# Route stage: one half of the one-hot tiles moves to the Scalar engine, low-part splitting of the later weight tiles moves from GpSimd to Vector, gathers run freely, and one more free pair is added

A Trainium2 kernel in raw Bass, reviewed for correctness before it was run.

## The reference

~~~python
import jax, jax.numpy as jnp
from jax import lax
import numpy as np
D_MODEL = 2048
BATCH = 1
SEQ = 512
DEPTH = 1
NORM_EPS = 1e-6
SSD_D_INNER = D_MODEL
SSD_HEAD_DIM = 64
SSD_N_HEADS = SSD_D_INNER // SSD_HEAD_DIM
SSD_D_STATE = 128
SSD_N_GROUPS = 8
SSD_CONV_WIDTH = 4
SSD_CONV_DIM = SSD_D_INNER + 2 * SSD_N_GROUPS * SSD_D_STATE
SSD_CHUNK = 128
HG_D = D_MODEL
HG_N_HEADS = 16
HG_K_DIM = HG_D // HG_N_HEADS
HG_V_DIM = HG_D // HG_N_HEADS
HG_KEY_TOTAL = HG_N_HEADS * HG_K_DIM
HG_VAL_TOTAL = HG_N_HEADS * HG_V_DIM
HG_CHUNK = 64
PEER_HEADS = 8
PEER_N_KEYS = 128
PEER_N_EXPERTS = PEER_N_KEYS * PEER_N_KEYS
PEER_TOPK = 16
PEER_D_QUERY = 256
PEER_D_HALF = PEER_D_QUERY // 2
PEER_TOKEN_BLOCK = 128
IN_SIZES = (SSD_D_INNER, SSD_CONV_DIM, SSD_N_HEADS, HG_KEY_TOTAL, HG_KEY_TOTAL, HG_VAL_TOTAL, HG_D, D_MODEL, D_MODEL)
IN_DIM = SSD_D_INNER + SSD_CONV_DIM + SSD_N_HEADS + 2 * HG_KEY_TOTAL + HG_VAL_TOTAL + HG_D + 2 * D_MODEL
kernel_name = 'hybrid_ssd_hgrn2_peer_block'
def _rms(x32):
    return x32 * lax.rsqrt(jnp.mean(jnp.square(x32), axis=-1, keepdims=True) + NORM_EPS)
def rmsnorm(x, w):
    return (_rms(x.astype(jnp.float32)) * w.astype(jnp.float32)).astype(x.dtype)
def group_rmsnorm(y32, w, groups):
    shp = y32.shape
    yg = _rms(y32.reshape(shp[:-1] + (groups, shp[-1] // groups)))
    return yg.reshape(shp) * w.astype(jnp.float32)
def causal_dwconv(u, w, b):
    k, ch = w.shape
    out = lax.conv_general_dilated(u, w[:, None, :], window_strides=(1,), padding=[(k - 1, 0)],
                                   dimension_numbers=('NWC', 'WIO', 'NWC'), feature_group_count=ch)
    return out + b
def segsum(a):
    t = a.shape[-1]
    aa = jnp.broadcast_to(a[..., :, None], a.shape + (t,))
    aa = jnp.where(jnp.tril(jnp.ones((t, t), dtype=bool), -1), aa, 0.0)
    cs = jnp.cumsum(aa, axis=-2)
    return jnp.where(jnp.tril(jnp.ones((t, t), dtype=bool), 0), cs, -jnp.inf)
def ssd_chunked(xdt, adt, bmat, cmat):
    b, l, h, p = xdt.shape
    g, n = bmat.shape[2], bmat.shape[3]
    r = h // g
    c, s = l // SSD_CHUNK, SSD_CHUNK
    xc = xdt.astype(jnp.float32).reshape(b, c, s, g, r, p)
    bc = bmat.astype(jnp.float32).reshape(b, c, s, g, n)
    cc = cmat.astype(jnp.float32).reshape(b, c, s, g, n)
    ac = adt.astype(jnp.float32).reshape(b, c, s, g, r).transpose(0, 3, 4, 1, 2)
    a_cum = jnp.cumsum(ac, axis=-1)
    lmat = jnp.exp(segsum(ac))
    cb = jnp.einsum('bclgn,bcsgn->bgcls', cc, bc)
    y_diag = jnp.einsum('bgrcls,bcsgrp->bclgrp', cb[:, :, None] * lmat, xc)
    decay_states = jnp.exp(a_cum[..., -1:] - a_cum)
    states = jnp.einsum('bcsgn,bgrcs,bcsgrp->bcgrpn', bc, decay_states, xc)
    states = jnp.concatenate([jnp.zeros_like(states[:, :1]), states], axis=1)
    chunk_decay = jnp.exp(segsum(jnp.pad(a_cum[..., -1], ((0, 0), (0, 0), (0, 0), (1, 0)))))
    states = jnp.einsum('bgrzc,bcgrpn->bzgrpn', chunk_decay, states)[:, :-1]
    y_off = jnp.einsum('bclgn,bcgrpn,bgrcl->bclgrp', cc, states, jnp.exp(a_cum))
    return (y_diag + y_off).reshape(b, l, h, p)
def hgrn2_chunked(q, k, v, log_f):
    b, l, h, dk = q.shape
    dv = v.shape[-1]
    c = l // HG_CHUNK
    def to_chunks(a):
        return a.astype(jnp.float32).reshape(b, c, HG_CHUNK, h, a.shape[-1]).transpose(1, 0, 3, 2, 4)
    causal = jnp.tril(jnp.ones((HG_CHUNK, HG_CHUNK), dtype=bool))[:, :, None]
    def step(state, inp):
        qc, kc, vc, gc = inp
        bcum = jnp.cumsum(gc, axis=2)
        diff = bcum[:, :, :, None, :] - bcum[:, :, None, :, :]
        decay = jnp.exp(jnp.where(causal, diff, -jnp.inf))
        scores = jnp.einsum('bhtk,bhsk,bhtsk->bhts', qc, kc, decay)
        o = (jnp.einsum('bhts,bhsv->bhtv', scores, vc)
             + jnp.einsum('bhtk,bhkv->bhtv', qc * jnp.exp(bcum), state))
        b_end = bcum[:, :, -1:, :]
        state = (jnp.exp(b_end[:, :, 0, :, None]) * state
                 + jnp.einsum('bhsk,bhsv->bhkv', kc * jnp.exp(b_end - bcum), vc))
        return state, o
    s0 = jnp.zeros((b, h, dk, dv), jnp.float32)
    _, o = lax.scan(step, s0, (to_chunks(q), to_chunks(k), to_chunks(v), to_chunks(log_f)))
    return o.transpose(1, 0, 3, 2, 4).reshape(b, l, h, dv)
def mixing_block(h, w_in, conv_w, conv_b, dt_bias, a_log, d_skip, ssd_norm_w, lb, hg_norm_w,
                 w_ssd_br, w_hg_br, w_out):
    bsz, seq, _ = h.shape
    f32 = jnp.float32
    split_at = [int(v) for v in np.cumsum(IN_SIZES)[:-1]]
    z, xbc, dt_raw, hq, hf, hi, hg, gate_s, gate_h = jnp.split(h @ w_in, split_at, axis=-1)
    xbc = jax.nn.silu(causal_dwconv(xbc, conv_w, conv_b))
    xs, bm, cm = jnp.split(xbc, [SSD_D_INNER, SSD_D_INNER + SSD_N_GROUPS * SSD_D_STATE], axis=-1)
    xs = xs.astype(f32).reshape(bsz, seq, SSD_N_HEADS, SSD_HEAD_DIM)
    bm = bm.reshape(bsz, seq, SSD_N_GROUPS, SSD_D_STATE)
    cm = cm.reshape(bsz, seq, SSD_N_GROUPS, SSD_D_STATE)
    dt = jax.nn.softplus(dt_raw.astype(f32) + dt_bias.astype(f32))
    a = -jnp.exp(a_log.astype(f32))
    y = ssd_chunked(xs * dt[..., None], a * dt, bm, cm) + d_skip.astype(f32)[:, None] * xs
    y = y.reshape(bsz, seq, SSD_D_INNER) * jax.nn.silu(z.astype(f32))
    y_ssd = group_rmsnorm(y, ssd_norm_w, SSD_N_GROUPS).astype(h.dtype)
    qh = jax.nn.silu(hq.astype(f32)).reshape(bsz, seq, HG_N_HEADS, HG_K_DIM)
    f = lb + (1.0 - lb) * jax.nn.sigmoid(hf.astype(f32))
    kh = (1.0 - f).reshape(bsz, seq, HG_N_HEADS, HG_K_DIM)
    log_f = jnp.log(f).reshape(bsz, seq, HG_N_HEADS, HG_K_DIM)
    vh = hi.reshape(bsz, seq, HG_N_HEADS, HG_V_DIM)
    o = hgrn2_chunked(qh, kh, vh, log_f)
    o = _rms(o) * hg_norm_w.astype(f32) * jax.nn.silu(hg.astype(f32).reshape(bsz, seq, HG_N_HEADS, HG_V_DIM))
    y_hg = o.reshape(bsz, seq, HG_D).astype(h.dtype)
    mix = jax.nn.sigmoid(gate_s) * (y_ssd @ w_ssd_br) + jax.nn.sigmoid(gate_h) * (y_hg @ w_hg_br)
    return mix @ w_out
def peer_ffn(h, w_q, sub_keys, u, v):
    bsz, seq, d = h.shape
    t = bsz * seq
    hf = h.reshape(t, d)
    q = (hf @ w_q).reshape(t, PEER_HEADS, 2, PEER_D_HALF)
    s = jnp.einsum('thpd,hpkd->thpk', q, sub_keys).astype(jnp.float32)
    s1, i1 = lax.top_k(s[:, :, 0], PEER_TOPK)
    s2, i2 = lax.top_k(s[:, :, 1], PEER_TOPK)
    kk = PEER_TOPK * PEER_TOPK
    cand_s = (s1[..., :, None] + s2[..., None, :]).reshape(t, PEER_HEADS, kk)
    cand_i = (i1[..., :, None] * PEER_N_KEYS + i2[..., None, :]).reshape(t, PEER_HEADS, kk)
    top_s, pos = lax.top_k(cand_s, PEER_TOPK)
    idx = jnp.take_along_axis(cand_i, pos, axis=-1)
    gate = jax.nn.softmax(top_s, axis=-1).astype(h.dtype)
    nb = t // PEER_TOKEN_BLOCK
    hk = PEER_HEADS * PEER_TOPK
    xb = hf.reshape(nb, PEER_TOKEN_BLOCK, d)
    ib = idx.reshape(nb, PEER_TOKEN_BLOCK, hk)
    gb = gate.reshape(nb, PEER_TOKEN_BLOCK, hk)
    def expert_block(args):
        xt, it, gt = args
        act = jax.nn.gelu(jnp.einsum('td,tkd->tk', xt, jnp.take(u, it, axis=0)), approximate=False)
        return jnp.einsum('tk,tkd->td', gt * act, jnp.take(v, it, axis=0))
    out = lax.map(expert_block, (xb, ib, gb))
    return out.reshape(bsz, seq, d)
def setup_inputs(seed: int = 0) -> dict:
    key = jax.random.key(seed)
    ks = jax.random.split(key, 24)
    f32 = jnp.float32
    nrm = lambda k, shp, sc: jax.random.normal(k, shp, f32) * sc
    dt0 = jnp.exp(jax.random.uniform(ks[5], (DEPTH, SSD_N_HEADS), f32, np.log(1e-3), np.log(1e-1)))
    return {
        'x': jax.random.normal(ks[0], (BATCH, SEQ, D_MODEL), f32),
        'norm_mix_w': 1.0 + nrm(ks[1], (DEPTH, D_MODEL), 0.02),
        'w_in': nrm(ks[2], (DEPTH, D_MODEL, IN_DIM), D_MODEL ** -0.5),
        'ssd_conv_w': nrm(ks[3], (DEPTH, SSD_CONV_WIDTH, SSD_CONV_DIM), SSD_CONV_WIDTH ** -0.5),
        'ssd_conv_b': nrm(ks[4], (DEPTH, SSD_CONV_DIM), 0.02),
        'ssd_dt_bias': dt0 + jnp.log(-jnp.expm1(-dt0)),
        'ssd_a_log': jnp.log(jax.random.uniform(ks[6], (DEPTH, SSD_N_HEADS), f32, 1.0, 16.0)),
        'ssd_d': 1.0 + nrm(ks[7], (DEPTH, SSD_N_HEADS), 0.1),
        'ssd_norm_w': 1.0 + nrm(ks[8], (DEPTH, SSD_D_INNER), 0.02),
        'hg_lb': nrm(ks[9], (DEPTH + 1, HG_KEY_TOTAL), 0.1),
        'hg_norm_w': 1.0 + nrm(ks[10], (DEPTH, HG_V_DIM), 0.02),
        'w_ssd_br': nrm(ks[11], (DEPTH, SSD_D_INNER, D_MODEL), SSD_D_INNER ** -0.5),
        'w_hg_br': nrm(ks[12], (DEPTH, HG_D, D_MODEL), HG_D ** -0.5),
        'w_out': nrm(ks[13], (DEPTH, D_MODEL, D_MODEL), D_MODEL ** -0.5),
        'norm_ffn_w': 1.0 + nrm(ks[14], (DEPTH, D_MODEL), 0.02),
        'peer_w_q': nrm(ks[15], (DEPTH, D_MODEL, PEER_HEADS * PEER_D_QUERY), D_MODEL ** -0.5),
        'peer_sub_keys': nrm(ks[16], (DEPTH, PEER_HEADS, 2, PEER_N_KEYS, PEER_D_HALF), PEER_D_HALF ** -0.5),
        'peer_u': nrm(ks[17], (DEPTH, PEER_N_EXPERTS, D_MODEL), D_MODEL ** -0.5),
        'peer_v': nrm(ks[18], (DEPTH, PEER_N_EXPERTS, D_MODEL), PEER_HEADS ** -0.5),
        'final_norm_w': 1.0 + nrm(ks[19], (D_MODEL,), 0.02),
    }
def reference(x, norm_mix_w, w_in, ssd_conv_w, ssd_conv_b, ssd_dt_bias, ssd_a_log, ssd_d, ssd_norm_w,
              hg_lb, hg_norm_w, w_ssd_br, w_hg_br, w_out, norm_ffn_w, peer_w_q, peer_sub_keys,
              peer_u, peer_v, final_norm_w):
    lb_all = jnp.cumsum(jax.nn.softmax(hg_lb.astype(jnp.float32), axis=0), axis=0)
    for layer in range(DEPTH):
        h = rmsnorm(x, norm_mix_w[layer])
        x = x + mixing_block(h, w_in[layer], ssd_conv_w[layer], ssd_conv_b[layer], ssd_dt_bias[layer],
                             ssd_a_log[layer], ssd_d[layer], ssd_norm_w[layer], lb_all[layer],
                             hg_norm_w[layer], w_ssd_br[layer], w_hg_br[layer], w_out[layer])
        h = rmsnorm(x, norm_ffn_w[layer])
        x = x + peer_ffn(h, peer_w_q[layer], peer_sub_keys[layer], peer_u[layer], peer_v[layer])
    return rmsnorm(x, final_norm_w)
_drawn_inputs = setup_inputs
def setup_inputs(seed=0):
    import zlib
    import numpy as np
    out = dict(_drawn_inputs(seed))
    spreads = {}
    factors = {'ssd_norm_w': 31.002,
     'hg_lb': 5.271,
     'hg_norm_w': 44.831,
     'final_norm_w': 24.684,
     'norm_ffn_w': 16.513}
    for name, (base, spread) in spreads.items():
        noise = np.random.default_rng([zlib.crc32(name.encode()), seed]).standard_normal(out[name].shape)
        drawn = base * np.exp(spread * noise) if base else spread * noise
        out[name] = __import__('jax').numpy.asarray(drawn.astype(out[name].dtype))
    for name, factor in factors.items():
        out[name] = (out[name] * factor).astype(out[name].dtype)
    return out
~~~

## The kernel before

This version passed the check below.

Parts that the change does not touch are left out, as marked.

~~~python
from contextlib import ExitStack, contextmanager
import numpy as np
import concourse.bass as bass
from concourse import mybir
F32 = mybir.dt.float32
F32R = mybir.dt.float32r
U32 = mybir.dt.uint32
ALU = mybir.AluOpType
ACT = mybir.ActivationFunctionType
AX_X = mybir.AxisListType.X
EXP_LN_SET = "natural_log_exp_and_others"
EXP_TANH_SET = "exp_and_others"
P = 128
T = 512
D = 2048
KT = D // P
CH = 128
NC = T // CH
EPS = 1e-6
SSD_GROUPS = 8
SSD_HEADS = 32
HPG = SSD_HEADS // SSD_GROUPS
HD = 64
SSD_TILES = 6
CONV = 4
HG_HEADS = 16
HG_TILES = 4
LEVELS = 7
HALVES = [CH >> (l + 1) for l in range(LEVELS)]
PEER_HEADS = 8
KEYS = 128
TOPK = 16
GT = 32
HK = PEER_HEADS * TOPK
PIECE = 4
OWN = CH
REST = T - OWN
NEG = -3.0e38
# ... lines 39 to 56 left out
def semaphores(nc, stage):
    with ExitStack() as ctx:
        made = []
        def sem(name):
            made.append(ctx.enter_context(nc.semaphore(f"{stage}_{name}")))
# ... lines 62 to 68 left out
class Ring:
    def __init__(self, nc, ctx):
        sb = lambda n, dt: ctx.enter_context(nc.sbuf_tensor(f"ring_{n}", [P, 2, D], dt))
        sem = lambda n: ctx.enter_context(nc.semaphore(f"ring_{n}"))
# ... lines 73 to 111 left out
def norm_stage(nc, name, src, weight, work, ones, eps, load=None, split=None, store=None, ring=None,
               first_tiles=None, keep=None, mean=None):
    with ExitStack() as ctx:
# ... lines 115 to 117 left out
        if mean is None:
            mean = ctx.enter_context(nc.psum_tensor(f"{name}_mean", [P, T], F32))
        rstd = ctx.enter_context(nc.sbuf_tensor(f"{name}_rstd", [P, T], F32))
# ... lines 121 to 124 left out
        QUARTER = KT // 4
# ... lines 126 to 200 left out
def ssd_stage(nc, dram, ring, h, const, y_out, following):
    G = SSD_GROUPS
    with ExitStack() as ctx:
        sb = lambda n, s, dt=F32: ctx.enter_context(nc.sbuf_tensor(f"sb_ssd_{n}", s, dt))
        ps = lambda n, s: ctx.enter_context(nc.psum_tensor(f"ssd_{n}", s, F32))
# ... lines 206 to 441 left out
        def _(dve):
# ... lines 443 to 496 left out
            def make_steps(p, c):
                for steps, part in ((steps_high, adt_high[:].bitcast(F32)), (steps_low, adt[:])):
                    ins = v.tensor_tensor(steps[:], const["upto"].unsqueeze(1).to_broadcast([P, HPG, CH]),
                                          part[:, c, ds(HPG * p, HPG)].unsqueeze(2).to_broadcast([P, HPG, CH]),
                                          ALU.mult)
                ins.then_inc(steps_ready, 1)
            def next_state(p, c):
                dve.wait_ge(b_done, NC * p + c + 1)
# ... lines 505 to 524 left out
            def body(u, proj, comp, fin):
                p, f = u - 1, u - 2
                for s in range(SSD_TILES):
                    if s == 0:
                        if fin:
                            dve.wait_ge(b_done, NC * f + NC)
                            for t in range(2):
                                ins = v.scalar_tensor_tensor(y[:, t], act_in[:, t], d_col[:, ds(2 * f + t, 1)],
                                                             ps_y[t][:], ALU.mult, ALU.add)
                            ins.then_inc(y_read, 1)
                            dve.wait_ge(y_read, f + 2)
                            v.tensor_tensor(y[:], y[:], act_in[:, 4:6], ALU.mult).then_inc(gated, 1)
# ... lines 537 to 548 left out
                    if s == 1:
# ... lines 550 to 554 left out
                        if fin:
                            dve.wait_ge(rooted, f + 2)
                            dve.wait_ge(y_stored, 32 * f + 32)
                            for t in range(2):
                                ins = v.scalar_tensor_tensor(y_norm[:, t], y[:, t], norm_w[:, ds(2 * f + t, 1)],
                                                             rstd[:], ALU.mult, ALU.mult)
                            ins.then_inc(y_ready, 1)
                    if s == 2:
                        if comp:
# ... lines 564 to 594 left out
def hg_stage(nc, dram, ring, h, const, y_out, following):
    H = HG_HEADS
    L7, L8, LK, LQ = LEVELS, LEVELS + 1, LEVELS + 2, LEVELS + 3
    with ExitStack() as ctx:
        sb = lambda n, s, dt=F32: ctx.enter_context(nc.sbuf_tensor(f"sb_hg_{n}", s, dt))
        ps = lambda n, s: ctx.enter_context(nc.psum_tensor(f"hg_{n}", s, F32))
# ... lines 601 to 653 left out
        FIRST_EXP = 5
        @block.sync
        def _(sp):
# ... lines 657 to 661 left out
            def store(p):
                sp.wait_ge(o_ready, p + 2)
                sp.dma_start(one(y_out[ds(p, 1)]), o_norm[:]).then_inc(o_stored, 16)
            for n in range(HG_TILES, 3 * HG_TILES):
                load_tile(sp, ring, n % 2, dram["w_hg"][n], n)
# ... lines 667 to 677 left out
        def _(act):
            chain = Chain(act, act_done)
            nc.scalar.preload_act_table_set(EXP_LN_SET)
            act.wait_ge(lb_step, 1)
            nc.scalar.activation(lb_in[:], lb_in[:], ACT.Exp).then_inc(lb_step, 1)
            def body(u, proj, comp, fin):
                p, e = u - 1, u - 2
# ... lines 685 to 690 left out
                if fin:
                    act.wait_ge(summed, e + 1)
                    chain.after(nc.scalar.activation(rstd[:], ps_k[:], ACT.Ln, bias=eps4[:], scale=1.0 / P))
                    nc.scalar.activation(ps_k[:], rstd[:], ACT.Exp, scale=-0.5).then_inc(rooted, 1)
                if proj:
                    act.wait_ge(ring.used, ring.base + HG_TILES * u + 3)
                    act.wait_ge(lev_ready, u + 1)
                    nc.scalar.activation(f[:], acc[0][:], ACT.Exp, scale=-1.0).then_inc(f_exp, 1)
                    next_high(1)
                    act.wait_ge(f_ready, u + 1)
                    nc.scalar.activation(b[:], f[:], ACT.Ln).then_inc(f_log, 1)
                    nc.scalar.preload_act_table_set(EXP_TANH_SET)
                    act.wait_ge(ring.used, ring.base + HG_TILES * u + 4)
                    nc.scalar.activation(sg[:], acc[1][:], ACT.Tanh, scale=0.5).then_inc(q_tanh, 1)
                    next_high(2)
                    act.wait_ge(lev_diff, 2 * u + 1)
                    nc.scalar.activation(lev[:, 0:FIRST_EXP], lev[:, 0:FIRST_EXP], ACT.Exp).then_inc(lev_exp, 1)
                    act.wait_ge(lev_diff, 2 * u + 2)
                    nc.scalar.activation(lev[:, FIRST_EXP:LK], lev[:, FIRST_EXP:LK], ACT.Exp).then_inc(lev_exp, 1)
                    act.wait_ge(lev_exp, 2 * u + 2)
                    if comp:
# ... lines 712 to 717 left out
                if proj:
                    next_high(3)
                    act.wait_ge(ring.used, ring.base + HG_TILES * u + 6)
                    act.wait_ge(acc_read, HG_TILES * u + 4)
                    nc.scalar.activation(sg[:], acc[1][:], ACT.Tanh, scale=0.5).then_inc(g_tanh, 1)
            body(0, True, False, False)
            body(1, True, True, False)
# ... lines 725 to 731 left out
        def _(pe):
# ... lines 733 to 757 left out
            def body(u, proj, comp, fin):
                p, e = u - 1, u - 2
                def half(s, i):
# ... lines 761 to 763 left out
                    if i == 0:
                        pe.wait_ge(ring.low_ready, ring.base + n + 1)
                        pe.wait_ge(acc_read, n + 1)
                    last = product(nc, acc[s % 2][:], ring.high[:, s % 2], ring.low[:, s % 2], h[0], h[1],
# ... lines 768 to 771 left out
                if fin:
                    pe.wait_ge(squared, e + 1)
                    nc.tensor.matmul(ps_k[:], const["ones"], o_sq[:], start=True, stop=True).then_inc(summed, 1)
                if comp:
                    pe.wait_ge(lev_ready, p + 2)
# ... lines 777 to 807 left out
        def _(dve):
# ... lines 809 to 820 left out
            vec.tensor_tensor(lb_in[:], lb_in[:], lb_max[:].unsqueeze(1).to_broadcast([P, 2, KT]),
                              ALU.subtract).then_inc(lb_step, 1)
            dve.wait_ge(lb_step, 2)
            chain.after(vec.tensor_tensor(lb_max[:], lb_in[:, 0], lb_in[:, 1], ALU.add))
            chain.after(vec.reciprocal(lb_max[:], lb_max[:]))
            chain.after(vec.tensor_tensor(lb[:, 0], lb_in[:, 0], lb_max[:], ALU.mult))
            chain.after(vec.tensor_scalar(lb[:, 1], lb[:, 0], -1.0, 1.0, ALU.mult, ALU.add))
            def low(u, s):
                slot, n = s % 2, HG_TILES * u + s
                dve.wait_ge(ring.high_ready, ring.base + n + 1)
                vec.tensor_tensor(ring.low[:, slot], ring.raw[:, slot], ring.high[:, slot].bitcast(F32),
                                  ALU.subtract).then_inc(ring.low_ready, 1)
            def take_f(u):
                dve.wait_ge(f_exp, u + 1)
# ... lines 835 to 841 left out
            def sum_logs(u):
                dve.wait_ge(f_log, u + 1)
                for c in range(NC):
                    tok = slice(c * CH, (c + 1) * CH)
                    ins = vec.tensor_tensor_scan(b[:, tok], const["ones"][:, 0:CH], b[:, tok], 0.0,
                                                 ALU.mult, ALU.add)
                ins.then_inc(b_ready, 1)
            def twice_swish(dst, src, tanh_done, value, taken):
                dve.wait_ge(tanh_done, value)
# ... lines 851 to 868 left out
            def exponents(u):
                dve.wait_ge(b_ready, u + 1)
                for l, w in enumerate(HALVES):
# ... lines 872 to 875 left out
                    if l == FIRST_EXP - 1:
                        ins.then_inc(lev_diff, 1)
                vec.tensor_copy(lev[:, L7], b[:])
                chunks = lambda x: x.rearrange("p (c t) -> p c t", c=NC)
                vec.tensor_tensor(chunks(lev[:, L8]), chunks(b[:])[:, :, CH - 1:CH].to_broadcast([P, NC, CH]),
                                  chunks(b[:]), ALU.subtract).then_inc(lev_diff, 1)
            def weigh(u, p, comp):
                for l, w in enumerate(HALVES):
# ... lines 884 to 959 left out
def mix_stage(nc, name, w, ring, h, y_src, prior, dst, following):
    with ExitStack() as ctx:
        sb = lambda n, s, dt=F32: ctx.enter_context(nc.sbuf_tensor(f"sb_{name}_{n}", s, dt))
        ps = lambda n, s: ctx.enter_context(nc.psum_tensor(f"{name}_{n}", s, F32))
# ... lines 964 to 979 left out
        def _(sp):
# ... lines 981 to 985 left out
            def rest(n, load):
# ... lines 987 to 989 left out
                if prior is not None:
                    sp.dma_start(before[:], one(prior[ds(n, 1)])).then_inc(before_landed, 16)
                sp.wait_ge(mixed_ready, n + 1)
                sp.dma_start(one(dst[ds(n, 1)]), mixed[:]).then_inc(stored, 16)
            with sp.Fori(0, KT - 1) as n:
                rest(n, True)
# ... lines 996 to 998 left out
        @block.gpsimd
        def _(pool):
            split_low_all(nc, pool, ring, 2 * KT)
        @block.scalar
        def _(act):
# ... lines 1004 to 1008 left out
            def body(n):
                act.wait_ge(ring.used, ring.base + 2 * n + 3)
                act.wait_ge(gate_ready, n + 1)
                nc.scalar.activation(half_tanh[:], acc[0][:], ACT.Tanh, scale=0.5).then_inc(gate_tanh, 1)
                split_high(nc, act, ring, 0, 2 * n + 2, n + 1)
            with act.Fori(0, KT - 1) as n:
# ... lines 1015 to 1018 left out
        def _(pe):
            def body(n, first):
                pe.wait_ge(ring.low_ready, ring.base + 2 * n + 1)
                if not first:
                    pe.wait_ge(gate_tanh, n)
                product(nc, acc[0][:], ring.high[:, 0], ring.low[:, 0], h[0], h[1]).then_inc(ring.used, 1)
                pe.wait_ge(ring.low_ready, ring.base + 2 * n + 2)
                if not first:
                    pe.wait_ge(mixed_ready, n)
# ... lines 1028 to 1033 left out
        def _(dve):
            chain = Chain(dve, vec_done)
            nc.vector.nop().then_inc(gate_ready, 1)
            for i in range(KT // PIECE):
                dve.wait_ge(y_high_ready, i + 1)
                piece = slice(i * PIECE, (i + 1) * PIECE)
                nc.vector.tensor_tensor(y_low[:, piece], y_raw[:, i % 2], y_high[:, piece].bitcast(F32),
                                        ALU.subtract).then_inc(y_low_ready, 1)
            def body(n, first):
                dve.wait_ge(gate_tanh, n + 1)
                if not first:
                    dve.wait_ge(mixed_ready, n)
                nc.vector.tensor_scalar(gate[:], half_tanh[:], 1.0, 0.5, ALU.add, ALU.mult).then_inc(gate_ready, 1)
                dve.wait_ge(gate_ready, n + 2)
                dve.wait_ge(ring.used, ring.base + 2 * n + 4)
# ... lines 1049 to 1062 left out
def out_stage(nc, dram, ring, m, mix, x_mid, mean, ones, following):
    with ExitStack() as ctx:
        sb = lambda n, s, dt=F32: ctx.enter_context(nc.sbuf_tensor(f"sb_out_{n}", s, dt))
# ... lines 1066 to 1068 left out
        acc = [ctx.enter_context(nc.psum_tensor(f"out_acc{i}", [P, T], F32)) for i in range(2)]
# ... lines 1070 to 1089 left out
        @block.gpsimd
        def _(pool):
            split_low_all(nc, pool, ring, KT)
        @block.scalar
# ... lines 1094 to 1112 left out
        def _(pe):
            nc.tensor.nop().then_inc(summed, 2)
            def project(n, slot):
                pe.wait_ge(ring.low_ready, ring.base + n + 1)
                pe.wait_ge(added, n + 1)
                product(nc, acc[slot][:], ring.high[:, slot], ring.low[:, slot], m_high, m_low,
# ... lines 1119 to 1132 left out
        def _(dve):
            nc.vector.nop().then_inc(added, 2)
            for i in range(KT // PIECE):
                dve.wait_ge(m_high_ready, i + 1)
                piece = slice(i * PIECE, (i + 1) * PIECE)
                nc.vector.tensor_tensor(m_low[:, piece], raw[:, i % 2], m_high[:, piece].bitcast(F32),
                                        ALU.subtract).then_inc(m_low_ready, 1)
            dve.wait_ge(x_landed, 16)
            with dve.Fori(0, KT // 2) as i:
# ... lines 1142 to 1145 left out
    ring.base += KT
def gather(pool, rows, table, row_of, k, slot):
    return pool.indirect_dma_start(rows[0:OWN, slot], None, table,
                                   bass.IndirectOffsetOnAxis(ap=row_of[0:OWN, k:k + 1], axis=0))
def route_stage(nc, dram, ring, h, const, scratch, row_of, weight, following):
    with ExitStack() as ctx:
        sb = lambda n, s, dt=F32: ctx.enter_context(nc.sbuf_tensor(f"sb_rt_{n}", s, dt))
        ps = lambda n, s: ctx.enter_context(nc.psum_tensor(f"rt_{n}", s, F32))
        sem = ctx.enter_context(semaphores(nc, "rt"))
        HEADS = PEER_HEADS
        FIRST = 4 * HEADS
        BEFORE = 2 * HEADS
        PAIRS = (KEYS - BEFORE) // 2
        GROUP = 4
        BANKS = 4
        BLOCK_TURNS = GT // GROUP // BANKS
        GATE_PAIRS = REST // GROUP // BANKS
        BLOCKS = REST // GT
        FREE_PAIRS = 2
        SLOTS = 4
        GATE_TILES = 2 * GATE_PAIRS
        LATE = KEYS - BEFORE - 2 * FREE_PAIRS - GATE_TILES
        def FETCHED(i):
            if i <= GATE_TILES:
                return i + min(i, SLOTS)
            return GATE_TILES + SLOTS + (HK - GATE_TILES - SLOTS) * (i - GATE_TILES) // LATE
        assert FETCHED(GATE_TILES + LATE) == HK
        table = sb("table", [P, 2, KEYS, GT])
        hot1 = sb("hot1", [P, 2, GROUP, KEYS])
        hot2 = sb("hot2", [P, 2, GROUP, KEYS])
        place = sb("place", [P, 2, T])
        gate = sb("gate", [P, T])
        gelu = sb("gelu", [P, 2, REST])
        count = sb("count", [P, P])
        ident = sb("ident", [P, P], F32R)
        h_tok = sb("h_tok", [P, D])
        rows = sb("rows", [P, SLOTS, D])
        dot = sb("dot", [P, SLOTS])
        dots = sb("dots", [P, HK])
        spare = table[:].rearrange("p b j t -> p (b j t)")
        at = [0]
        def carve(*shape):
            n = int(np.prod(shape))
            at[0] += n
            assert at[0] <= 2 * KEYS * GT
            names = "abcde"[:len(shape)]
# ... lines 1192 to 1201 left out
        half_at = carve(NC, TOPK).bitcast(U32)
        half_pos = carve(NC, TOPK)
        hit = pair
        best = carve(NC, PEER_HEADS, TOPK)
        total = carve(NC, PEER_HEADS)
        chosen = carve(2, NC, PEER_HEADS, TOPK)
        acc = [ps(f"acc{i}", [P, T]) for i in range(2)]
        ps_score = [ps(f"score{i}", [P, NC, KEYS]) for i in range(2)]
        ps_gate = [ps(f"gate{i}", [P, T]) for i in range(BANKS)]
        acc_read = sem("acc_read")
        score_done = sem("score_done")
        score_read = sem("score_read")
        gelu_stored = [sem("gelu_stored0"), sem("gelu_stored1")]
        exp_in, exp_done, gates_ready, turned, vec_done = (
            sem(n) for n in ("exp_in", "exp_done", "gates_ready", "turned", "vec_done"))
        hot_ready = sem("hot_ready")
        made = sem("made")
        taken = sem("taken")
        table_stored = sem("table_stored")
        ident_ready, h_turned, h_taken = sem("ident_ready"), sem("h_turned"), sem("h_taken")
        own_ready = sem("own_ready")
        gathered = [sem(f"gathered{i}") for i in range(SLOTS)]
        dotted = sem("dotted")
        dot_kept = sem("dot_kept")
        own_gelu = sem("own_gelu")
        block = ctx.enter_context(nc.Block())
        @block.sync
        def _(sp):
            for half in range(2):
                a, b = slice(half * KT // 2, (half + 1) * KT // 2), slice(half * P // 2, (half + 1) * P // 2)
                sp.dma_start(keys[:, a], dram["sub_keys"][:, a]).then_inc(table_stored, 16)
                sp.dma_start(count[:, b], dram["count"][:, b]).then_inc(gelu_stored[half], 16)
            def load_query(n, head, s):
                load_tile(sp, ring, s, one(dram["w_query"][ds(2 * head + s, 1)]), n)
            def load_keys(n, key, slot):
                load_tile(sp, ring, slot, one(dram["u_tiles"][ds(key, 1)]), n)
            def store(n, key, s):
                sp.wait_ge(acc_read, n + 3)
                sp.dma_start(one(scratch["gelu"][ds(key, 1)]), gelu[:, s]).then_inc(gelu_stored[s], 16)
            load_keys(2, 0, 0)
            load_keys(3, 1, 1)
# ... lines 1243 to 1267 left out
            def gate_block(blk, buf):
                with sp.Fori(0, BLOCK_TURNS) as j:
                    turn(blk * BLOCK_TURNS + j + FREE_PAIRS)
                sp.wait_ge(taken, blk * (GT // GROUP) + (GT // GROUP + BANKS))
                sp.dma_start(scratch["gates"][ds(blk, 1)].rearrange("b i j t -> (b i) j t"),
                             table[:, buf]).then_inc(table_stored, 16)
# ... lines 1274 to 1276 left out
            with sp.Fori(FREE_PAIRS + GATE_PAIRS, PAIRS - 2) as i:
                turn(i)
            turn(PAIRS - 2, 1)
            load_ahead(sp, ring, FIRST + 2 * PAIRS, following)
            turn(PAIRS - 1, 0)
            sp.wait_ge(table_stored, 16 * (BLOCKS + 2))
            for s in range(2):
                sp.wait_ge(gelu_stored[s], 16 * (KEYS // 2 + 1))
        @block.gpsimd
        def _(pool):
            def fetch(k):
                pool.wait_ge(dotted, k + 1)
                gather(pool, rows, dram["u_rows"], row_of, k, k % SLOTS).then_inc(gathered[k % SLOTS], 16)
            split_low_all(nc, pool, ring, FIRST + 2 * FREE_PAIRS)
            pool.wait_ge(own_ready, 1)
            tiles = 2 * PAIRS - 2 * FREE_PAIRS
            for i in range(tiles):
                n = FIRST + 2 * FREE_PAIRS + 1 + i
                split_low(nc, pool, ring, n % 2, n)
                for k in range(FETCHED(i), FETCHED(i + 1)):
                    fetch(k)
        @block.scalar
        def _(act):
            nc.scalar.activation(ident[:], const["ident"], ACT.Copy).then_inc(ident_ready, 1)
            def next_high(n, pair, s):
                split_high(nc, act, ring, 1 - s, n + 1, pair + s)
            def activate(n, s, turns):
                act.wait_ge(ring.used, ring.base + n + 3)
                act.wait_ge(gelu_stored[s], 16 * turns + 16)
                nc.scalar.activation(gelu[:, s], acc[s][:, 0:REST], ACT.Gelu).then_inc(acc_read, 1)
            with act.Fori(0, HEADS) as i:
                for s in range(2):
                    next_high(4 * i + s, 2 * i, s)
                    act.wait_ge(ring.used, ring.base + 4 * i + (s + 3))
                    act.wait_ge(score_done, 2 * i + (s + 1))
                    nc.scalar.activation(query[:, s], acc[s][:], ACT.Copy).then_inc(acc_read, 1)
                for s in range(2):
                    next_high(4 * i + (2 + s), 2 * i + 1, s)
                    activate(4 * i + (2 + s), s, i)
            def pair(i):
                for s in range(2):
                    next_high(2 * i + (FIRST + s), i + FIRST // 2, s)
                    activate(2 * i + (FIRST + s), s, i + HEADS)
            act.wait_ge(exp_in, 1)
            nc.scalar.activation(best, best, ACT.Exp).then_inc(exp_done, 1)
            for i in range(FREE_PAIRS):
                pair(i)
            def gate_block(blk, buf):
                act.wait_ge(table_stored, 16 * blk + 16)
                with act.Fori(0, BLOCK_TURNS) as j:
                    i = blk * BLOCK_TURNS + j
                    for s in range(2):
                        next_high(2 * i + (FIRST + 2 * FREE_PAIRS + s), i + (FIRST // 2 + FREE_PAIRS), s)
                        activate(2 * i + (FIRST + 2 * FREE_PAIRS + s), s, i + (HEADS + FREE_PAIRS))
                        for b in range(s * BANKS // 2, (s + 1) * BANKS // 2):
                            act.wait_ge(made, BANKS * i + (b + 1 + BANKS))
                            nc.scalar.activation(
                                table[:, buf, :, ds((j * BANKS + b) * GROUP, GROUP)].rearrange("p j t -> p t j"),
                                ps_gate[b][:].rearrange("p (t j) -> p t j", t=GROUP), ACT.Copy).then_inc(taken, 1)
            with act.Fori(0, BLOCKS // 2) as b2:
                for buf in range(2):
                    gate_block(2 * b2 + buf, buf)
            with act.Fori(FREE_PAIRS + GATE_PAIRS, PAIRS) as i:
                pair(i)
            act.wait_ge(dot_kept, HK + SLOTS)
            nc.scalar.activation(dots[0:OWN], dots[0:OWN], ACT.Gelu).then_inc(own_gelu, 1)
        @block.tensor
        def _(pe):
            nc.tensor.nop().then_inc(score_done, 2)
# ... lines 1346 to 1351 left out
            last.then_inc(h_turned, 1)
            def project(n, s, tokens=slice(OWN, T)):
                pe.wait_ge(ring.low_ready, ring.base + n + 1)
                pe.wait_ge(acc_read, n + 1)
                product(nc, acc[s][:, 0:tokens.stop - tokens.start], ring.high[:, s], ring.low[:, s], h[0], h[1],
# ... lines 1357 to 1371 left out
                match(i, 1)
                project(4 * i + 3, 1)
            for n in range(FIRST, FIRST + 2 * FREE_PAIRS):
                project(n, n % 2)
            pe.wait_ge(gates_ready, 1)
            for a, src in enumerate((chosen[:, 0], chosen[:, 1], best)):
                for c in range(NC):
                    last = nc.tensor.transpose(ps_gate[a][:, c * P:(c + 1) * P],
                                               src[:, c].rearrange("p h k -> p (h k)"), const["ident"])
            last.then_inc(turned, 1)
            with pe.Fori(0, GATE_PAIRS) as i:
                for s in range(2):
                    project(2 * i + (FIRST + 2 * FREE_PAIRS + s), s)
                    for b in range(s * BANKS // 2, (s + 1) * BANKS // 2):
                        pe.wait_ge(hot_ready, BANKS * i + (b + 1))
                        pe.wait_ge(taken, BANKS * i + (b + 1))
                        for g in range(GROUP):
                            last = nc.tensor.matmul(ps_gate[b][:, g * KEYS:(g + 1) * KEYS], hot1[:, b % 2, g],
                                                    hot2[:, b % 2, g], start=True, stop=True)
                        last.then_inc(made, 1)
            with pe.Fori(FREE_PAIRS + GATE_PAIRS, PAIRS) as i:
                for s in range(2):
                    project(2 * i + (FIRST + s), s)
        @block.vector
        def _(dve):
            vec = nc.vector
            chain = Chain(dve, vec_done)
            vec.nop().then_inc(acc_read, 2)
            vec.nop().then_inc(score_read, 2)
            vec.nop().then_inc(made, BANKS)
            vec.nop().then_inc(taken, BANKS)
            vec.nop().then_inc(dotted, SLOTS)
            vec.nop().then_inc(dot_kept, SLOTS)
            for s in range(2):
                dve.wait_ge(gelu_stored[s], 16)
            dve.wait_ge(h_turned, 1)
            for a in range(KT // 4):
                ins = vec.tensor_copy(h_tok[0:OWN, a * 4 * P:(a + 1) * 4 * P], ps_gate[a][0:OWN])
            ins.then_inc(h_taken, 1)
            def top_of(dst, dst_at, src):
                for j in range(0, TOPK, 8):
# ... lines 1413 to 1444 left out
            of_rows = total.rearrange("p c h -> p (c h)").unsqueeze(2).to_broadcast([P, NC * PEER_HEADS, TOPK])
            chain.after(vec.tensor_copy(total, best[:, :, :, 0]))
            vec.tensor_tensor(flat, flat, of_rows, ALU.subtract).then_inc(exp_in, 1)
            dve.wait_ge(exp_done, 1)
            chain.after(vec.tensor_reduce(total, best, AX_X, ALU.add))
            chain.after(vec.reciprocal(total, total))
            vec.tensor_tensor(flat, flat, of_rows, ALU.mult).then_inc(gates_ready, 1)
            first_at = [chosen[0:OWN, half, 0].rearrange("p h k -> p (h k)") for half in range(2)]
            chain.after(vec.scalar_tensor_tensor(dots[0:OWN], first_at[1], float(KEYS), first_at[0],
                                                 ALU.mult, ALU.add))
            vec.tensor_copy(row_of[0:OWN], dots[0:OWN]).then_inc(own_ready, 1)
            dve.wait_ge(gates_ready, 1)
            chain.after(vec.tensor_copy(weight[0:OWN], best[0:OWN, 0].rearrange("p h k -> p (h k)")))
            dve.wait_ge(turned, 1)
            vec.tensor_copy(place[:, 0], ps_gate[0][:])
            vec.tensor_copy(place[:, 1], ps_gate[1][:])
            chain.after(vec.tensor_copy(gate[:], ps_gate[2][:]))
            def take_dot(k, slot, turn):
                dve.wait_ge(gathered[slot], 16 * turn + 16)
                dve.wait_ge(dot_kept, k + 1)
                vec.tensor_tensor_reduce(rows[0:OWN, slot], rows[0:OWN, slot], h_tok[0:OWN], 1.0, 0.0,
                                         ALU.mult, ALU.add, dot[0:OWN, slot:slot + 1]).then_inc(dotted, 1)
                dve.wait_ge(dotted, k + (1 + SLOTS))
                vec.tensor_copy(dots[0:OWN, ds(k, 1)], dot[0:OWN, slot:slot + 1]).then_inc(dot_kept, 1)
            def hot_rows(i, b):
                dve.wait_ge(made, BANKS * i + (b + 3))
                for g in range(GROUP):
                    t = (i * BANKS + b) * GROUP + (OWN + g)
                    vec.tensor_scalar(hot1[:, b % 2, g], count[:], place[:, 0, ds(t, 1)], gate[:, ds(t, 1)],
                                      ALU.is_equal, ALU.mult)
                    ins = vec.tensor_scalar(hot2[:, b % 2, g], count[:], place[:, 1, ds(t, 1)], None,
                                            ALU.is_equal)
                ins.then_inc(hot_ready, 1)
            with dve.Fori(0, GATE_PAIRS // 2) as i:
                for q in range(2):
                    hot_rows(2 * i + q, 0)
                    hot_rows(2 * i + q, 1)
                    take_dot(4 * i + 2 * q, 2 * q, i)
                    hot_rows(2 * i + q, 2)
                    hot_rows(2 * i + q, 3)
                    take_dot(4 * i + (2 * q + 1), 2 * q + 1, i)
            with dve.Fori(GATE_PAIRS // 2, HK // SLOTS) as i:
                for slot in range(SLOTS):
                    take_dot(4 * i + slot, slot, i)
            dve.wait_ge(own_gelu, 1)
            vec.tensor_tensor(weight[0:OWN], weight[0:OWN], dots[0:OWN], ALU.mult)
    ring.base += KT + KEYS
def output_stage(nc, dram, ring, x_mid, const, scratch, row_of, weight):
    with ExitStack() as ctx:
        sb = lambda n, s, dt=F32: ctx.enter_context(nc.sbuf_tensor(f"sb_op_{n}", s, dt))
        sem = ctx.enter_context(semaphores(nc, "op"))
        GROUP = 4
        N = KEYS // GROUP
        OUTS = 8
        more_high, more_low = sb("more_high", [P, 2, D], F32R), sb("more_low", [P, 2, D], F32R)
        v_high = [ring.high[:, 0], ring.high[:, 1], more_high[:, 0], more_high[:, 1]]
        v_low = [ring.low[:, 0], ring.low[:, 1], more_low[:, 0], more_low[:, 1]]
        gelu, gate = sb("gelu", [P, GROUP, REST]), sb("gate", [P, REST // GT, GROUP, GT])
        w = sb("w", [P, GROUP, REST])
# ... lines 1504 to 1506 left out
        ps_out = [ctx.enter_context(nc.psum_tensor(f"op_out{i}", [P, T], F32)) for i in range(OUTS)]
# ... lines 1508 to 1537 left out
        @block.gpsimd
        def _(pool):
            for k in range(HK):
                pool.wait_ge(summed, k + 1)
                gather(pool, rows, dram["v_rows"], row_of, k, k % 4).then_inc(gathered[k % 4], 16)
        @block.scalar
        def _(act):
            def high(g, s):
                act.wait_ge(ring.landed[s % 2], 32 * g + (8 * ring.base + 16 * (s // 2) + 16))
                if s % 2 == 0:
                    act.wait_ge(half_done, 2 * g + (s // 2 + 1))
                nc.scalar.activation(v_high[s], ring.raw[:, s % 2], ACT.Copy).then_inc(ring.high_ready, 1)
            def weights_high(g, buf):
                act.wait_ge(weighted, g + 1)
# ... lines 1552 to 1567 left out
        def _(pe):
            nc.tensor.nop().then_inc(half_done, 2)
            def group(g, buf):
                pe.wait_ge(w_ready, g + 1)
                for half in range(2):
                    pe.wait_ge(ring.low_ready, ring.base + 4 * g + (2 * half + 2))
                    for d in range(OUTS):
                        pe.wait_ge(out_added, 2 * OUTS * g + (OUTS * half + d + 1))
# ... lines 1576 to 1587 left out
            pe.wait_ge(out_added, 2 * OUTS * N + OUTS)
            pe.wait_ge(summed, HK + 4)
            for d in range(KT):
                last = nc.tensor.transpose(ps_out[d // 4][:, d % 4 * OWN:(d % 4 + 1) * OWN],
# ... lines 1592 to 1594 left out
        def _(dve):
# ... lines 1596 to 1598 left out
            def add_rows(k, slot, turn):
                dve.wait_ge(gathered[slot], 16 * turn + 16)
                dve.wait_ge(summed, k + 4)
                vec.scalar_tensor_tensor(total[0:OWN], rows[0:OWN, slot], weight[0:OWN, ds(k, 1)], total[0:OWN],
                                         ALU.mult, ALU.add).then_inc(summed, 1)
            def low(n, slot):
                dve.wait_ge(ring.high_ready, ring.base + n + 1)
                vec.tensor_tensor(v_low[slot], ring.raw[:, slot % 2], v_high[slot].bitcast(F32),
                                  ALU.subtract).then_inc(ring.low_ready, 1)
            def weigh(g):
                dve.wait_ge(in_landed, 32 * g + 32)
                vec.tensor_tensor(*(a.rearrange("p j (b t) -> p j b t", t=GT) for a in (w[:], gelu[:])),
                                  gate[:].rearrange("p b j t -> p j b t"), ALU.mult).then_inc(weighted, 1)
            def weights_low(g, buf):
                dve.wait_ge(w_split, g + 1)
                vec.tensor_tensor(w_low[:, buf], w[:], w_high[:, buf].bitcast(F32), ALU.subtract).then_inc(w_ready, 1)
            def add_outputs(g, half, buf, following):
                for d in range(OUTS):
# ... lines 1617 to 1649 left out
def peer_front(nc, dram, ring, h, const, vecs, mix, scratch, row_of, weight):
    with ExitStack() as tmp:
        x_mid = tmp.enter_context(nc.sbuf_tensor("x_mid_front", [P, KT, T], F32))
        mean = tmp.enter_context(nc.psum_tensor("mean_of_squares", [P, T], F32))
        out_stage(nc, dram, ring, h, mix, x_mid, mean, const["ones"], dram["w_query"])
        work = tmp.enter_context(nc.sbuf_tensor("ffn_work", [P, KT, T], F32))
# ... lines 1656 to 1659 left out
def peer_back(nc, dram, ring, const, vecs, scratch, row_of, weight, out):
    with ExitStack() as ctx:
        x_mid = ctx.enter_context(nc.sbuf_tensor("x_mid_back", [P, KT, T], F32))
        output_stage(nc, dram, ring, x_mid, const, scratch, row_of, weight)
        work = ctx.enter_context(nc.sbuf_tensor("final_work", [P, KT, T], F32))
        norm_stage(nc, "final", x_mid, vecs["final_norm_w"], work, const["ones"], const["eps"], store=out)
SHAPES = {
# ... lines 1667 to 1678 left out
def program(nc):
    dram = {n: nc.dram_tensor(n, s, F32, kind="ExternalInput").ap() for n, s in SHAPES.items()}
    out = nc.dram_tensor("out_t", [P, KT, T], F32, kind="ExternalOutput").ap()
    y_ssd = nc.dram_tensor("y_ssd", [KT, P, T], F32).ap()
    y_hg = nc.dram_tensor("y_hg", [KT, P, T], F32).ap()
    mix_s = nc.dram_tensor("mix_s", [KT, P, T], F32).ap()
    mix = nc.dram_tensor("mix", [KT, P, T], F32).ap()
    scratch = {n: nc.dram_tensor(n, s, F32).ap() for n, s in (
        ("gates", [REST // GT, P, KEYS, GT]), ("gelu", [KEYS, P, REST]), ("x_mid", [P, KT, T]))}
    with ExitStack() as ctx:
        sb = lambda n, s, dt=F32: ctx.enter_context(nc.sbuf_tensor(n, s, dt))
# ... lines 1690 to 1692 left out
        with ExitStack() as rings:
            ring = Ring(nc, rings)
            with ExitStack() as products:
                h = [products.enter_context(nc.sbuf_tensor(f"h_{n}", [P, KT, T], F32R)) for n in ("high", "low")]
                with ExitStack() as tmp:
                    x = tmp.enter_context(nc.sbuf_tensor("x", [P, KT, T], F32))
                    work = tmp.enter_context(nc.sbuf_tensor("x_work", [P, KT, T], F32))
# ... lines 1700 to 1707 left out
def load_constants(nc, ctx, dram):
    sb = lambda n, s: ctx.enter_context(nc.sbuf_tensor(n, s, F32))
# ... lines 1710 to 1712 left out
    landed = ctx.enter_context(nc.semaphore("c_landed"))
# ... lines 1714 to 1779 left out
~~~

## The change

The change rebalances the routing stage across engines. The second one-hot matrix `hot2` is now built on the Scalar engine as `relu(1 - |count - place|)`, while the Vector engine keeps `hot1` and takes over the low-part subtraction of the weight tiles from the gate section onward. GpSimd then only issues the row gathers, paced by `dotted`. The exponential is delayed until after two of three free pairs, so that the Scalar engine has useful work while Vector finishes top-k.

~~~diff
--- before.py
+++ after.py
@@ -1160,20 +1160,15 @@
         BANKS = 4
         BLOCK_TURNS = GT // GROUP // BANKS
         GATE_PAIRS = REST // GROUP // BANKS
         BLOCKS = REST // GT
-        FREE_PAIRS = 2
+        FREE_PAIRS, EXP_AFTER = 3, 2
         SLOTS = 4
-        GATE_TILES = 2 * GATE_PAIRS
-        LATE = KEYS - BEFORE - 2 * FREE_PAIRS - GATE_TILES
-        def FETCHED(i):
-            if i <= GATE_TILES:
-                return i + min(i, SLOTS)
-            return GATE_TILES + SLOTS + (HK - GATE_TILES - SLOTS) * (i - GATE_TILES) // LATE
-        assert FETCHED(GATE_TILES + LATE) == HK
+        LATE_PAIRS = PAIRS - FREE_PAIRS - GATE_PAIRS
         table = sb("table", [P, 2, KEYS, GT])
         hot1 = sb("hot1", [P, 2, GROUP, KEYS])
         hot2 = sb("hot2", [P, 2, GROUP, KEYS])
+        far = sb("far", [P, GROUP, KEYS])
         place = sb("place", [P, 2, T])
         gate = sb("gate", [P, T])
         gelu = sb("gelu", [P, 2, REST])
         count = sb("count", [P, P])
@@ -1213,9 +1208,11 @@
         score_read = sem("score_read")
         gelu_stored = [sem("gelu_stored0"), sem("gelu_stored1")]
         exp_in, exp_done, gates_ready, turned, vec_done = (
             sem(n) for n in ("exp_in", "exp_done", "gates_ready", "turned", "vec_done"))
-        hot_ready = sem("hot_ready")
+        hot_ready, ones_at = sem("hot_ready"), sem("ones_at")
+        distanced = sem("distanced")
+        placed = sem("placed")
         made = sem("made")
         taken = sem("taken")
         table_stored = sem("table_stored")
         ident_ready, h_turned, h_taken = sem("ident_ready"), sem("h_turned"), sem("h_taken")
@@ -1288,14 +1285,10 @@
                 pool.wait_ge(dotted, k + 1)
                 gather(pool, rows, dram["u_rows"], row_of, k, k % SLOTS).then_inc(gathered[k % SLOTS], 16)
             split_low_all(nc, pool, ring, FIRST + 2 * FREE_PAIRS)
             pool.wait_ge(own_ready, 1)
-            tiles = 2 * PAIRS - 2 * FREE_PAIRS
-            for i in range(tiles):
-                n = FIRST + 2 * FREE_PAIRS + 1 + i
-                split_low(nc, pool, ring, n % 2, n)
-                for k in range(FETCHED(i), FETCHED(i + 1)):
-                    fetch(k)
+            for k in range(HK):
+                fetch(k)
         @block.scalar
         def _(act):
             nc.scalar.activation(ident[:], const["ident"], ACT.Copy).then_inc(ident_ready, 1)
             def next_high(n, pair, s):
@@ -1316,18 +1309,33 @@
             def pair(i):
                 for s in range(2):
                     next_high(2 * i + (FIRST + s), i + FIRST // 2, s)
                     activate(2 * i + (FIRST + s), s, i + HEADS)
-            act.wait_ge(exp_in, 1)
-            nc.scalar.activation(best, best, ACT.Exp).then_inc(exp_done, 1)
             for i in range(FREE_PAIRS):
+                if i == EXP_AFTER:
+                    act.wait_ge(exp_in, 1)
+                    nc.scalar.activation(best, best, ACT.Exp).then_inc(exp_done, 1)
                 pair(i)
+            def ones_of(i, b):
+                if b == 0:
+                    act.wait_ge(placed, 1)
+                act.wait_ge(ones_at, BANKS * i + b)
+                for g in range(GROUP):
+                    t = (i * BANKS + b) * GROUP + (OWN + g)
+                    ins = nc.scalar.activation(far[:, g], count[:], ACT.Abs, bias=place[:, 1, ds(t, 1)])
+                ins.then_inc(distanced, 1)
+                act.wait_ge(distanced, BANKS * i + (b + 1))
+                act.wait_ge(made, BANKS * i + (b + 3))
+                nc.scalar.activation(hot2[:, b % 2], far[:], ACT.Relu, bias=const["ones"][:, 0:1],
+                                     scale=-1.0).then_inc(ones_at, 1)
             def gate_block(blk, buf):
                 act.wait_ge(table_stored, 16 * blk + 16)
                 with act.Fori(0, BLOCK_TURNS) as j:
                     i = blk * BLOCK_TURNS + j
                     for s in range(2):
                         next_high(2 * i + (FIRST + 2 * FREE_PAIRS + s), i + (FIRST // 2 + FREE_PAIRS), s)
+                        for b in range(s * BANKS // 2, (s + 1) * BANKS // 2):
+                            ones_of(i, b)
                         activate(2 * i + (FIRST + 2 * FREE_PAIRS + s), s, i + (HEADS + FREE_PAIRS))
                         for b in range(s * BANKS // 2, (s + 1) * BANKS // 2):
                             act.wait_ge(made, BANKS * i + (b + 1 + BANKS))
                             nc.scalar.activation(
@@ -1383,8 +1391,9 @@
                 for s in range(2):
                     project(2 * i + (FIRST + 2 * FREE_PAIRS + s), s)
                     for b in range(s * BANKS // 2, (s + 1) * BANKS // 2):
                         pe.wait_ge(hot_ready, BANKS * i + (b + 1))
+                        pe.wait_ge(ones_at, BANKS * i + (b + 1))
                         pe.wait_ge(taken, BANKS * i + (b + 1))
                         for g in range(GROUP):
                             last = nc.tensor.matmul(ps_gate[b][:, g * KEYS:(g + 1) * KEYS], hot1[:, b % 2, g],
                                                     hot2[:, b % 2, g], start=True, stop=True)
@@ -1456,9 +1465,9 @@
             dve.wait_ge(gates_ready, 1)
             chain.after(vec.tensor_copy(weight[0:OWN], best[0:OWN, 0].rearrange("p h k -> p (h k)")))
             dve.wait_ge(turned, 1)
             vec.tensor_copy(place[:, 0], ps_gate[0][:])
-            vec.tensor_copy(place[:, 1], ps_gate[1][:])
+            vec.tensor_scalar(place[:, 1], ps_gate[1][:], -1.0, None, ALU.mult).then_inc(placed, 1)
             chain.after(vec.tensor_copy(gate[:], ps_gate[2][:]))
             def take_dot(k, slot, turn):
                 dve.wait_ge(gathered[slot], 16 * turn + 16)
                 dve.wait_ge(dot_kept, k + 1)
@@ -1469,24 +1478,33 @@
             def hot_rows(i, b):
                 dve.wait_ge(made, BANKS * i + (b + 3))
                 for g in range(GROUP):
                     t = (i * BANKS + b) * GROUP + (OWN + g)
-                    vec.tensor_scalar(hot1[:, b % 2, g], count[:], place[:, 0, ds(t, 1)], gate[:, ds(t, 1)],
-                                      ALU.is_equal, ALU.mult)
-                    ins = vec.tensor_scalar(hot2[:, b % 2, g], count[:], place[:, 1, ds(t, 1)], None,
-                                            ALU.is_equal)
+                    ins = vec.tensor_scalar(hot1[:, b % 2, g], count[:], place[:, 0, ds(t, 1)], gate[:, ds(t, 1)],
+                                            ALU.is_equal, ALU.mult)
                 ins.then_inc(hot_ready, 1)
+            def low(n, slot):
+                dve.wait_ge(ring.high_ready, ring.base + n + 1)
+                vec.tensor_tensor(ring.low[:, slot], ring.raw[:, slot], ring.high[:, slot].bitcast(F32),
+                                  ALU.subtract).then_inc(ring.low_ready, 1)
             with dve.Fori(0, GATE_PAIRS // 2) as i:
                 for q in range(2):
+                    n = 4 * i + (FIRST + 2 * FREE_PAIRS + 2 * q)
                     hot_rows(2 * i + q, 0)
                     hot_rows(2 * i + q, 1)
+                    low(n + 1, 1)
                     take_dot(4 * i + 2 * q, 2 * q, i)
                     hot_rows(2 * i + q, 2)
                     hot_rows(2 * i + q, 3)
+                    low(n + 2, 0)
                     take_dot(4 * i + (2 * q + 1), 2 * q + 1, i)
-            with dve.Fori(GATE_PAIRS // 2, HK // SLOTS) as i:
-                for slot in range(SLOTS):
-                    take_dot(4 * i + slot, slot, i)
+            late = FIRST + 2 * FREE_PAIRS + 2 * GATE_PAIRS + 1
+            dots_from = 2 * GATE_PAIRS
+            for j in range(2 * LATE_PAIRS):
+                low(late + j, (j + 1) % 2)
+                done, following_dots = (min(HK, dots_from + j + j // 2), min(HK, dots_from + j + 1 + (j + 1) // 2))
+                for k in range(done, following_dots):
+                    take_dot(k, k % SLOTS, k // SLOTS)
             dve.wait_ge(own_gelu, 1)
             vec.tensor_tensor(weight[0:OWN], weight[0:OWN], dots[0:OWN], ALU.mult)
     ring.base += KT + KEYS
 def output_stage(nc, dram, ring, x_mid, const, scratch, row_of, weight):
~~~

## The check

The check is the build for the chip, then a run in the instruction-level simulator with its race detector on. The run must end, and the outputs must be finite and agree with the reference within bounds. The ways it can end:

A. it passes
B. a data race: two accesses to the same memory (SBUF, PSUM or DRAM) that nothing orders, a PSUM bank conflict among them
C. a semaphore race: a wait that different increments can meet, or an increment or clear that is not ordered with a wait and can change what the wait sees
D. deadlock or hang: instructions wait on each other for ever, whether the build finds the cycle, the simulator stops, or the run times out
E. NaN or inf turns up in an output or on the way
F. wrong values: finite, but they differ from the reference by more than the check allows
G. a read of memory that was never written or still holds another tile's data, or an access out of bounds
H. the build refuses the kernel: no space, an operand or instruction that the hardware rules do not allow, or a check of the builder such as low-precision accumulation
I. the chip stops the program with an error

## The review, before the run

Constants: FIRST = 32, PAIRS = 56, GATE_PAIRS = 24, FREE_PAIRS = 3 and LATE_PAIRS = 29. The stage consumes tiles 0 to 143, and tile 144 is the next stage's tile 0.

**Tile coverage of the low split.** The old Pool loop began at `FIRST + 2 * FREE_PAIRS + 1`, so `split_low_all(..., N)` covers n = 1..N. Pool now covers 1..38. Vector's gate loop covers 39..86 and its late loop 87..144. Slots agree: 39 goes to slot 1, 40 to slot 0, 144 to slot 0. The count is complete.

**Handover of `ring.low_ready` (least trust).** This semaphore used to have one producer in this stage; now it has two.
- Pool's low(38) waits only for `high_ready >= base+39`. Vector's low(39) waits only for `high_ready >= base+40`.
- ACT makes high(39) after product 37 frees slot 1. Product 37 needs low(37), not low(38).
- Vector's nearest other waits before low(39), its own chain apart, are `turned`, which proves product 37, and `made >= 3` and `made >= 4`, which its own nop of 4 satisfies.
- The first wait of Vector on Pool's later work is `gathered` in `take_dot(0)`. It stands after `low(n + 1, 1)`.

Nothing therefore orders Pool's 38th increment before Vector's first. PE's `project(38)` waits for `low_ready >= base+39`, and either increment can supply that value. If Vector's came first, PE would read `ring.low[:, 0]` while Pool still writes it. A reload of raw slot 0 that waits on the same count would be exposed too.

The Trainium architecture overview says engines run in parallel and synchronise only through semaphores. Timing probably favours Pool, since product 37 lies in between, but that is not an order. Every later low in this stage is on Vector.

**`ones_at`, `distanced`, `far`, `hot2`.** ACT alone increments the first two. `ones_at >= 4i+b` protects `far` from the preceding Relu's read. `distanced >= 4i+b+1` orders the four Abs before Relu. `made >= 4i+b+3` means step 4i+b-2 is done (initial 4), which is the previous user of `hot2[:, b % 2]`. PE waits on both `hot_ready` and `ones_at`. Safe.

**`placed`, `count`.** ACT waits for `placed` before reading `place[:, 1]`. Earlier `activate` calls waited on both `gelu_stored` halves, so `count` has landed.

**Deadlock.** `exp_in` now follows tiles 32 to 35, and PE does not need `gates_ready` before tile 37. In a gate turn, `next_high` precedes `ones_of`, so Vector's low can proceed. The `made` values that `ones_of` needs were already awaited by earlier takes, except the first two, 3 and 4, which Vector's own nop of 4 supplies. No cycle found.

**Gathers and dots.** `fetch(k)` waits `dotted >= k+1`, so reduction k-4 is complete before its slot is reused. Gate turns take k = 0..47. The late formula covers 48..127 and reaches 128 at j = 53. `dot_kept` ends at 132 = HK + SLOTS.

**Numerics.** `count` and `place` are integers, so `relu(1-|d|)` is exactly 1 or 0. The Trainium ScalarE page says relu and abs come with every table set.

**Space.** Visible tensors plus `h` and the ring take about 202.5 KiB, and `far` adds 2 KiB. The Trainium SBUF page gives about 208 KiB usable. Constants, `row_of` and `weight` should fit, but tightly.

**Operands.** The Abs bias has an offset from two loop variables. Single-variable dynamic scalars were already used on Vector. Small build risk.

Chances: A 17%, B 12%, C 58%, D 3%, E 1%, F 2%, G 1%, H 5%, I 1%.

Forecast: C

## The result

The version failed with a semaphore race.

~~~text
SemaphoreRace: DVE (I-9264) increments semaphore 104:ring_low_ready from 231 to 232 and is not ordered after SP (I-5998)'s wait for it >= 231, which can be met by Pool (I-6228) (incremented it to 231) and also by this update: on hardware the wait may pass after either.
~~~

## The repair

A later version passed the same check. Against the failing version:

~~~diff
--- before.py
+++ after.py
@@ -1480,18 +1480,19 @@
                 for g in range(GROUP):
                     t = (i * BANKS + b) * GROUP + (OWN + g)
                     ins = vec.tensor_scalar(hot1[:, b % 2, g], count[:], place[:, 0, ds(t, 1)], gate[:, ds(t, 1)],
                                             ALU.is_equal, ALU.mult)
                 ins.then_inc(hot_ready, 1)
             def low(n, slot):
                 dve.wait_ge(ring.high_ready, ring.base + n + 1)
                 vec.tensor_tensor(ring.low[:, slot], ring.raw[:, slot], ring.high[:, slot].bitcast(F32),
                                   ALU.subtract).then_inc(ring.low_ready, 1)
+            dve.wait_ge(ring.low_ready, ring.base + (FIRST + 2 * FREE_PAIRS + 1))
             with dve.Fori(0, GATE_PAIRS // 2) as i:
                 for q in range(2):
                     n = 4 * i + (FIRST + 2 * FREE_PAIRS + 2 * q)
                     hot_rows(2 * i + q, 0)
                     hot_rows(2 * i + q, 1)
                     low(n + 1, 1)
                     take_dot(4 * i + 2 * q, 2 * q, i)
                     hot_rows(2 * i + q, 2)
                     hot_rows(2 * i + q, 3)
~~~

## Why

**The fault.** The change gave `ring.low_ready` a second producer inside the route stage without ordering the handover from the first.

Pool still runs `split_low_all(nc, pool, ring, FIRST + 2 * FREE_PAIRS)`, which now ends with tile 32 + 6 = 38. Vector's new `low(n + 1, 1)` starts at tile 39, because `n` is 38 in the first trip with `q` = 0. Both add one to the same counter.

**The arithmetic.** Tile t is announced when the count reaches `ring.base + t + 1`. The visible constants give a base of 192: 6 × 8 for the SSD stage, 4 × 16 for HG, 2 × 16 for each of two mix stages, and 16 for the out stage. The advances of the first three are on lines left out.

With that base, Pool's tile 38 takes the count from 230 to 231, and Vector's tile 39 takes it from 231 to 232. These are the message's "incremented it to 231" and "from 231 to 232".

**What Vector waits for.** `low` waits only on `ring.high_ready >= ring.base + n + 1`, here 232. The Scalar engine makes that high part in the first gate turn, after `activate` of tile 37 in the last free pair. That `activate` waits for product 37, which needs Pool's low part of tile 37 and not of tile 38. `turned` proves no more than product 37. The two `made` waits in `hot_rows` ask for 3 and 4, which Vector's own nop of `BANKS` supplies. The first `gathered` wait comes after `low(n + 1, 1)` in code order.

So Pool's subtraction for tile 38 and Vector's increment for tile 39 are unordered. A wait for 231 can be met by either.

**Who is harmed.** The tool names SP's wait for 231. It fits the reload of raw slot 0 behind tile 38, though the body of `load_tile` is left out. PE's `project(38)` waits for the same value, `ring.base + n + 1` = 231. Whether the checker would have reported that wait as well is not shown, since it gave one message.

**The repair.** One line removes the race:

`dve.wait_ge(ring.low_ready, ring.base + (FIRST + 2 * FREE_PAIRS + 1))`

Its value is 192 + 39 = 231. It stands before the gate loop, so all of Vector's increments in this stage come after it, and only Pool's tile 38 can satisfy it. From then on Vector can never be the one that brings the count to 231, and a passed wait for 231 always means that tile 38 is split.

This cures the fault rather than silencing the check. Later tiles need no such line, because from tile 39 on Vector alone increments in this stage.

The repair changes nothing else. The `ones_of` work on the Scalar engine, the `far` buffer, `EXP_AFTER` and the free-running gathers stayed as they were and passed.

## On a chip

It could do harm on a chip: if Vector's increment came first, PE could read `ring.low[:, 0]` half written, and SP, if its wait guards the reload of raw slot 0, could overwrite raw data that Pool still reads, giving wrong values. This rests on the code and on the Trainium architecture overview, which says that engines run in parallel and synchronise only through semaphores. How often the bad order would occur is not shown; once tile 38 can start on Pool, it has at least the time of the activation of tile 37 and the next high split to finish, plus whatever is left of product 37.

## The review in hindsight

The review was right in cause and letter. The deciding step was to list the waits of Vector nearest its first `low` and ask what each one proves: `turned` proves product 37, the `made` waits are met by Vector's own nop, and `gathered` stands too late. That left "Nothing therefore orders Pool's 38th increment before Vector's first", which is the pair in the tool's message.

It built the case on PE's `project(38)` and mentioned SP's reload only as a conditional remark. The tool named SP. Both wait for the same value, so the cause is the same.

It left the count as `base+39` and did not work out the base. The visible tile counts give 192, and so the 231 that the tool printed.

## What to carry to other kernels

When work that increments a counting semaphore moves from one engine to another partway through a sequence, check the handover: if both keep the same semaphore and a wait asks for the old producer's final count, the new producer's first increment must be ordered after the old producer's last. A wait on the new producer's input is not enough if that input depends only on an earlier step of the old producer. One wait by the new producer on the semaphore itself, at the old producer's final count, closed the gap here.
